# A change to a kernel

A Trainium2 kernel in raw Bass. Each change is traced through the code before it is run; then its result is given, and at the end why.

## The inputs

From the reference program:

~~~python
D_MODEL = 1024
BATCH = 1
SEQ = 1024
DEPTH = 2
DEC_BATCH = 1
DEC_SEQ = 64
PAST_LEN = 2048
CHUNK = 64
N_EVEN = (DEPTH + 1) // 2
N_ODD = DEPTH // 2
PLE_DIM = 256
D_A = D_MODEL // 2
CONV_W = 3
H_F = 8
HD_F = 64
D_F = H_F * HD_F
D_MIX = D_A + D_F
IN_COLS = 3 * D_A + 3 * D_F + H_F
IN_SPLITS = (D_A, 2 * D_A, 3 * D_A, 3 * D_A + D_F, 3 * D_A + 2 * D_F, 3 * D_A + 3 * D_F)
QBLK = 128
HD_R = 64
H_R = D_MODEL // HD_R
LORA_W = 64
LORA_A = 64
LORA_G = 128
D_FF = -(-8 * D_MODEL // (3 * 256)) * 256
NORM_EPS = 1e-6
GN_EPS = 64e-5
L2_EPS = 1e-12
NEG_INF = -1e30
RWKV_NAMES = ('r_mu', 'r_w_r', 'r_w_k', 'r_w_v', 'r_w_o', 'r_w0', 'r_w1', 'r_w2', 'r_a0', 'r_a1', 'r_a2',
              'r_g1', 'r_g2', 'r_k_k', 'r_k_a', 'r_r_k', 'r_ln_w', 'r_ln_b')
kernel_name = 'hybrid_conv_fox_rwkv7_stream_step'
~~~

The reference program's inputs, by name, type and shape:

~~~text
x_prompt: float32 [1, 1024, 1024]
x_sample: float32 [1, 64, 1024]
p_prompt: float32 [2, 1, 1024, 256]
p_sample: float32 [2, 1, 64, 256]
cache_k: float32 [1, 1, 2048, 8, 64]
cache_v: float32 [1, 1, 2048, 8, 64]
cache_logf: float32 [1, 1, 2048, 8]
state_conv: float32 [1, 1, 2, 512]
state_shift: float32 [1, 1, 1024]
state_wkv: float32 [1, 1, 16, 64, 64]
mix_norm_pre: float32 [2, 1024]
mix_norm_post: float32 [2, 1024]
ffn_norm_pre: float32 [2, 1024]
ffn_norm_post: float32 [2, 1024]
e_w_in: float32 [1, 1024, 3080]
e_b_f: float32 [1, 8]
e_conv_w: float32 [1, 3, 512]
e_w_out: float32 [1, 1024, 1024]
r_mu: float32 [1, 6, 1024]
r_w_r: float32 [1, 1024, 1024]
r_w_k: float32 [1, 1024, 1024]
r_w_v: float32 [1, 1024, 1024]
r_w_o: float32 [1, 1024, 1024]
r_w0: float32 [1, 1024]
r_w1: float32 [1, 1024, 64]
r_w2: float32 [1, 64, 1024]
r_a0: float32 [1, 1024]
r_a1: float32 [1, 1024, 64]
r_a2: float32 [1, 64, 1024]
r_g1: float32 [1, 1024, 128]
r_g2: float32 [1, 128, 1024]
r_k_k: float32 [1, 1024]
r_k_a: float32 [1, 1024]
r_r_k: float32 [1, 16, 64]
r_ln_w: float32 [1, 1024]
r_ln_b: float32 [1, 1024]
f_w_gate: float32 [2, 1024, 2816]
f_w_up: float32 [2, 1024, 2816]
f_w_down: float32 [2, 2816, 1024]
ple_norm: float32 [2, 1024]
ple_gate: float32 [2, 1024, 1024]
ple_proj: float32 [2, 256, 1024]
~~~

## The kernel

This version passes the check below. Parts that the changes do not touch are left out, as marked.

~~~python
from contextlib import ExitStack, contextmanager
import numpy as np
import concourse.bass as bass
from concourse import mybir
F32 = mybir.dt.float32
F32R = mybir.dt.float32r
BF16 = mybir.dt.bfloat16
U8 = mybir.dt.uint8
ALU = mybir.AluOpType
ACT = mybir.ActivationFunctionType
AX_X = mybir.AxisListType.X
P = 128
D = 1024
KT = D // P
SEQ, DEC, PAST = 1024, 64, 2048
PAD = 2
P0 = PAD
S0 = PAD + SEQ + PAD
T = S0 + DEC
# ... lines 20 to 23 left out
NA = DA // P
HF = 8
# ... lines 26 to 29 left out
NP_ = PLE // P
HR = 16
NPAIR = HR // 2
C = 64
NCHUNK = SEQ // C
NALL = PAST + DEC
# ... lines 36 to 42 left out
DOWN = (6, 5)
ROWS = [(qb, n0, min(P * (qb + 1), n0 + 512) - n0) for qb in range(SEQ // P) for n0 in range(0, P * (qb + 1), 512)]
COLS = [(f, kb, max(0, P * kb - 512 * f)) for f in range(2) for kb in range(4 * f + 4)]
FIRST_HALF = [sum(qb < 4 for qb, _, _ in ROWS), sum(f == 0 for f, _, _ in COLS)]
NBLK = PAST // P + 1
# ... lines 48 to 58 left out
V = {n: i for i, n in enumerate(VEC)}
# ... lines 60 to 65 left out
class Tally:
    def __init__(self, engine):
        self.engine, self.n, self.per, self.i = engine, {}, {}, None
    def val(self, name, off=0):
        base = self.n.get(name, 0) + off
        if self.per.get(name):
            return self.i * self.per[name] + base
        return base
    def some(self, name, off=0):
        return bool(self.per.get(name)) or self.n.get(name, 0) + off > 0
    def up(self, name, k=1):
        self.n[name] = self.n.get(name, 0) + k
        return self.val(name)
    @contextmanager
    def loop(self, times, **per):
        before = dict(self.n)
# ... lines 82 to 89 left out
    def unit(self):
        s = self.n.get("mm_done", 0) % 2
        return s, self.up("mm_done"), self.up(f"read{s}")
    def skip(self, units):
        for _ in range(units):
            self.unit()
# ... lines 96 to 102 left out
def build_trunk(nc, I, O, stop=99):
    ctx = ExitStack()
    with ctx:
        def sb(name, shape, dt=F32):
            return ctx.enter_context(nc.sbuf_tensor(name, shape, dt))
# ... lines 108 to 111 left out
        with ExitStack() as rounded:
            Hr, Ar, Br, Wr, TMr, DWr = (rounded.enter_context(nc.sbuf_tensor(n, shape, F32R)) for n, shape in (
                ("H_r", [P, KT, T]), ("A_r", [P, KT, T]), ("B_r", [P, NF, T]), ("W_r", [P, SLOTS, WCOLS]),
                ("TM_r", [P, 4, T]), ("DW_r", [P, 2, DOWN[0] * P])))
        H = sb("H", [P, KT, T])
        A = sb("A", [P, KT, T])
# ... lines 118 to 124 stand in the diff
        convs = sb("convs", [P, NA, 2])
        bf = sb("bf", [HF, 1])
        mub = sb("mub", [P, 6, KT])
        kab = sb("kab", [P, KT])
        eps = sb("eps", [P, 2])
        last = sb("last", [P, 2, KT])
        identb = sb("identb", [P, P], BF16)
        causb = sb("causb", [P, P + C], BF16)
        lvl = sb("lvl", [P, len(LEVELS), C], U8)
        mx = sb("mx", [P, 12])
        ps = ctx.enter_context(nc.psum_tensor("ps", [P, 8, 512], F32))
        Af = A[:, :, :].rearrange("p a n -> p (a n)")
        Bf = B[:, :, :].rearrange("p a n -> p (a n)")
        Tf = TM[:, :, :].rearrange("p a n -> p (a n)")
# ... lines 139 to 144 left out
            m = t.n.get("wh", 0)
            t.up("wh")
            return UPPER[t.stage][m % 2]
        def enter(t, stage):
            t.stage, t.n["wh"] = stage, 0
# ... lines 150 to 169 stand in the diff
        Vt = Bf[:, 16 * T:16 * T + 9 * 512].rearrange("p (b n) -> p b n", b=9)
        HEAD = [slice(0, C), slice(C, P)]
        Lb = [{n: B[:, 4 * u + j, :] for j, n in enumerate("rkwa")} for u in range(2)]
        key2 = [A[:, 0, :], A[:, 1, :]]
# ... lines 174 to 176 left out
        o_ = 0
        def part(cols):
            nonlocal o_
            o_ += NPAIR * cols
            return Bf[:, o_ - NPAIR * cols:o_].rearrange("p (a n) -> p a n", a=NPAIR)
# ... lines 182 to 197 left out
        def pieces(p, j=0):
            return sum(PIECES[:p]) + j
        def groups(p, j=0):
            return sum(GROUPS[:p]) + j
        def halves(p, f=0):
            return sum(HALVES[:p]) + f
# ... lines 204 to 208 left out
        def k(name):
            o, n = CST[name]
            return cst[:, o:o + n]
# ... lines 212 to 217 left out
        d_cum = scratch("d_cum", [HF, SEQ])
        d_cums = scratch("d_cums", [HF, NALL])
# ... lines 220 to 222 left out
        d_y = scratch("d_y", [P, KT, T])
        d_bk = scratch("d_bk", [NPAIR, P, (NCHUNK + 1) * P])
        d_ar = scratch("d_ar", [NPAIR, P, (NCHUNK + 1) * P])
        d_v = scratch("d_v", [NPAIR, P, (NCHUNK + 1) * C])
# ... lines 227 to 233 stand in the diff
                 "zi0", "zi1", "z_dup", "g_done", "g_ready", "m_init", "tok_done", "tok_read", "n_done", "n_ready", "mt_done", "mt_ready", "a_done", "a_ready", "u_done", "u_ready", "st_done", "oo_done", "oo_read", "st_read", "m_ready", "m0_ready", "y_done", "y_ready",
                 "z_done", "t_done", "m_first", "c_done", "c_ready", "c_u", "c_st", "c_in", "chunk_done", "st_ready", "state_in", "state_out", "pa_done", "pb_done",
                 "y_out0", "y_out1", "y_in", "y_used", "mid_ready", "mid_hi", "mid_split", "o_all", "l_in", "l_out", "dve_p", "act_p", "pool_p", "gn_ready"]
        S = {n: sem(n) for n in names}
# ... lines 238 to 241 left out
        def _(sp):
# ... lines 243 to 253 left out
            for j in range(KT):
                sp.dma_start(H[:, j, :], I["x"][:, j, :]).then_inc(S["x_in"], 16)
            sp.dma_start(Bf[:, 8 * T:8 * T + KT * 512], I["wv"]).then_inc(S["wv_in"], 16)
# ... lines 257 to 264 left out
            def channel_mixer(l):
# ... lines 266 to 278 left out
                sp.dma_start(B[:, 0:NP_, :], I["p"][l]).then_inc(S["p_in"], 16)
# ... lines 280 to 300 left out
        def _(pe):
# ... lines 302 to 304 left out
            def unit(chunks, xs, cols=P, rows=P, ws=None):
                s, mm, rd = t.unit()
                pe.wait_ge(S[f"read{s}"], t.val(f"read{s}", -1))
                n, total = 0, sum(chunks)
                for count in chunks:
                    w = t.n.get("chunk", 0)
                    slot = w % SLOTS
                    t.up("chunk")
                    t.up("w_used")
                    pe.wait_ge(S[f"w{slot}"], t.up(f"w{slot}", 16))
                    for j in range(count):
                        for c in range(NCH):
                            ins = nc.tensor.matmul(
                                ps[0:cols, NCH * s + c, 0:CH], W[0:rows, slot, j * cols:(j + 1) * cols],
                                xs[n][0:rows, c * CH:(c + 1) * CH], start=(n == 0), stop=(n == total - 1))
                            if j == 0 and c == 0:
                                first_use(ins)
                        n += 1
                ins.then_inc(S["mm_done"], 1)
            def split_unit(xh, xl, cols=P, arriving=False, chunks=(KT,), mids=False):
                s, mm, rd = t.unit()
                pe.wait_ge(S[f"read{s}"], t.val(f"read{s}", -1))
                k0, total = 0, sum(chunks)
                for count in chunks:
                    slot, _ = t.chunk()
                    t.up("w_used")
                    pe.wait_ge(S["wl_ready"], t.up("wl_ready"))
                    wh, wl = wh_of(t), Wr[:, slot, 0:KT * P]
                    for j in range(count):
                        k1 = k0 + j
                        if arriving:
                            pe.wait_ge(S["xl_ready"], t.up("xl_ready"))
                        if mids:
                            pe.wait_ge(S["mid_split"], t.up("mid_split"))
                        for n, (w, x) in enumerate(((wh, xh), (wh, xl), (wl, xh))):
                            for c in range(NCH):
                                ins = nc.tensor.matmul(ps[0:cols, NCH * s + c, 0:CH], w[:, j * cols:(j + 1) * cols],
                                                       x[k1][:, c * CH:(c + 1) * CH],
                                                       start=(k1 == 0 and n == 0), stop=(k1 == total - 1 and n == 2))
                                if j == 0 and n == 0 and c == 0:
                                    first_use(ins)
                    k0 += count
                ins.then_inc(S["mm_done"], 1)
# ... lines 348 to 358 left out
            def norm_direct():
# ... lines 360 to 370 left out
                pe.sem_inc(S["sq_used"], 1)
            def wait_normed():
                pe.wait_ge(S["normed"], t.up("normed", KT))
            xl, xh = ([x[:, j, :] for j in range(KT)] for x in (Ar, Hr))
# ... lines 375 to 390 left out
            for tt in range(9):
# ... lines 392 to 394 left out
                c0, n = (P0 + P * tt, P) if tt < 8 else (S0, DEC)
                for j in range(KT):
                    if tt == 0:
                        pe.wait_ge(S["xl_ready"], t.up("xl_ready"))
                    for m, (x, w) in enumerate(((xh, wvh3), (xh, wvl3), (xl, wvh3))):
                        ins = nc.tensor.matmul(ps[0:n, NCH * s, :], x[j][:, c0:c0 + n], w[:, j, :],
                                               start=(j == 0 and m == 0), stop=(j == KT - 1 and m == 2))
                ins.then_inc(S["mm_done"], 1)
            enter(t, "first")
            with t.loop(2, chunk=4, w_used=4, wl_ready=4, wh=4, mm_done=4, read0=2, read1=2, w0=16, w1=16, w2=16, w3=16):
# ... lines 405 to 412 stand in the diff
            def turn_sums():
# ... lines 414 to 435 stand in the diff
                p = NA + i
                if j == 0:
                    pe.wait_ge(S[f"kv_in{i % 3}"], 32 * (1 + i // 3))
                    if i == 0:
                        pe.wait_ge(S["qn_ready"], 1)
                        pe.wait_ge(S["cumk_in"], 16)
                pe.wait_ge(S["s_read"], pieces(p, j) - (1 if j else 0))
                pe.wait_ge(S["mb_read"], halves(p))
                n = 512 if j < NGRP - 1 else C
                keys = CK[i][:, 512 * j:512 * j + n] if j < NGRP - 1 else B[:, NA + i, S0:T]
                nc.tensor.matmul(ps[:, j % 2, 0:n], QN[:, i, :], keys, start=True, stop=False, skip_group_check=True)
                ins = nc.tensor.matmul(ps[:, j % 2, 0:n], SEL[:, i, :], cumk[:, 512 * j:512 * j + n],
# ... lines 448 to 451 left out
                ins.then_inc(S["s_done"], 1)
            def spread(p, f):
                if p < NA:
                    pe.wait_ge(S["s_read"], pieces(p, len(ROWS) if f else FIRST_HALF[0]))
                    if halves(p, f):
                        pe.wait_ge(S["mb_read"], halves(p, f))
                    for h in range(2):
                        for a in range(4):
                            col = TOP[p % 2][h][:, 4 * f + a:4 * f + a + 1]
                            ins = nc.tensor.matmul(ps[:, h, P * a:P * a + P], col.to_broadcast([P, P]), k("ident"),
                                                   start=True, stop=True)
                else:
                    pe.wait_ge(S["s_read"], pieces(p, NGRP))
                    ins = nc.tensor.matmul(ps[:, 0, 0:P], TOP[p % 2][0][:, 0:1].to_broadcast([P, P]), k("ident"),
                                           start=True, stop=True)
                ins.then_inc(S["mb_done"], 1)
            def turned(p, j):
                g = groups(p, j)
                if g >= 2:
                    pe.wait_ge(S["x_ready"], 2 * (g - 1))
# ... lines 472 to 491 left out
                ins.then_inc(S["turn_done"], 1)
            def values(p, j):
                g = groups(p, j)
                pe.wait_ge(S["e_ready"], 2 * (g + 1))
                if p < NA:
                    f, kb, c0 = COLS[j]
                    if kb == 0 and halves(p, f):
                        pe.wait_ge(S["o_read"], halves(p, f))
                    for bank in (6, 7):
                        for h, r in enumerate(HEAD):
                            w = Vt[:, kb, P * p + C * h:P * p + C * h + C] if bank == 6 else k("ones")[:, 0:C]
                            ins = nc.tensor.matmul(ps[r, bank, c0:512], w, EXP[g % 3][:, h, c0:512], start=(kb == 0),
                                                   stop=(kb == 4 * f + 3), skip_group_check=True)
                else:
                    i = p - NA
                    if j == 0:
                        pe.wait_ge(S["o_read"], halves(p))
                    for a in range(4 if j < NGRP - 1 else 1):
                        kb = 4 * j + a
                        n = P if j < NGRP - 1 else C
                        for bank in (6, 7):
                            for h, r in enumerate(HEAD):
                                w = (CV[i][:, kb, r] if j < NGRP - 1 else Vt[0:C, 8, P * i + C * h:P * i + C * h + C]) \
                                    if bank == 6 else k("ones")[0:n, 0:C]
# ... lines 516 to 529 stand in the diff
            for p in range(2 * NA):
                for j in range(GROUPS[p]):
                    if ahead(p, j):
                        turned(*ahead(p, j))
                    if p + 1 < NA:
                        if j == FIRST_HALF[0]:
                            spread(p + 1, 0)
                        scores(p + 1, j)
                        if j == len(ROWS) - 1:
                            spread(p + 1, 1)
# ... lines 540 to 545 left out
            pe.wait_ge(S["o_read"], halves(2 * NA))
# ... lines 547 to 550 left out
            def channel_mixer():
# ... lines 552 to 556 left out
                xl, xh = ([x[:, j, :] for j in range(KT)] for x in (Ar, Hr))
# ... lines 558 to 578 left out
                xh = [Br[:, NP_ + j, :] for j in range(KT)]
# ... lines 580 to 819 left out
        def _(act):
# ... lines 821 to 827 left out
            def root(scale=1.0 / D, e=0):
                s, mm, rd = t.unit()
                act.wait_ge(S["mm_done"], mm)
                nc.scalar.activation(c3(TM[:, 3, :]), pset(s), ACT.Ln, scale=scale,
                                     bias=eps[:, e:e + 1]).then_inc(S[f"read{s}"], 1)
                act.wait_ge(S[f"read{s}"], rd)
                nc.scalar.activation(TM[:, 3, :], TM[:, 3, :], ACT.Exp, scale=-0.5).then_inc(S["rs_ready"], 1)
# ... lines 835 to 839 left out
            def upper(src, dst):
                for j in range(KT):
                    act.wait_ge(S["normed"], t.up("normed"))
                    nc.scalar.activation(dst[j], src[j], ACT.Copy).then_inc(S["xh_ready"], 1)
            def upper_of_block():
                for j in range(KT):
                    nc.scalar.activation(Br[:, j, :], B[:, 8 + j, :], ACT.Copy).then_inc(S["xh_ready"], 1)
# ... lines 847 to 855 left out
            Vt = Bf[:, 16 * T:16 * T + 9 * 512].rearrange("p (b n) -> p b n", b=9)
            for tt in range(9):
                s, mm, rd = t.unit()
                act.wait_ge(S["mm_done"], mm)
                n = P if tt < 8 else DEC
                nc.scalar.activation(Vt[0:n, tt, :], ps[0:n, NCH * s, :], ACT.Copy).then_inc(S[f"read{s}"], 1)
# ... lines 862 to 869 stand in the diff
                act.wait_ge(S["mm_done"], mm)
# ... lines 871 to 889 stand in the diff
                    if p:
                        act.wait_ge(S["x_ready"], 2 * groups(p - 1, len(COLS) if f else FIRST_HALF[1]))
                    nc.scalar.activation(MB[f], ps[:, 0:2, :], ACT.Copy).then_inc(S["mb_read"], 1)
                else:
                    act.wait_ge(S["x_ready"], 2 * (groups(p - 1) if p > NA else groups(p - 1, FIRST_HALF[1])))
                    nc.scalar.activation(MBS[p % 2], ps[:, 0, 0:P], ACT.Copy).then_inc(S["mb_read"], 1)
            def exp(p, j):
                g = groups(p, j)
                if p < NA:
                    f, kb, c0 = COLS[j]
                    for h in range(2):
                        E = EXP[g % 3][:, h, c0:512]
                        act.wait_ge(S["x_ready"], 2 * g + h + 1)
                        nc.scalar.activation(E, E, ACT.Exp, scale=0.125).then_inc(S["e_ready"], 1)
                else:
                    E = Tf[:, SEQ * (g % 3):SEQ * (g % 3) + 512] if j < NGRP - 1 else Tf[0:C, SEQ * (g % 3):SEQ * (g % 3) + P]
                    act.wait_ge(S["x_ready"], 2 * g + 2)
                    nc.scalar.activation(E, E, ACT.Exp, scale=0.125).then_inc(S["e_ready"], 2)
            def total(p, f, last):
                n = 512 if p < NA else C
                act.wait_ge(S["v_done"], groups(p, last) + 1)
                if halves(p, f):
                    act.wait_ge(S["o_read"], halves(p, f))
# ... lines 913 to 919 stand in the diff
            exp(0, 1)
            for p in range(2 * NA):
                for j in range(GROUPS[p]):
                    if p + 1 < NA and j == FIRST_HALF[0]:
                        spread(p + 1, 0)
                    if p + 1 < NA and j == len(ROWS) - 1:
                        spread(p + 1, 1)
                    if NA <= p + 1 < 2 * NA and j == NGRP // 2:
                        spread(p + 1, 0)
# ... lines 929 to 934 left out
            def output_tiles(count):
                log_and_exp()
                for j in range(count):
                    s, mm, rd = t.unit()
                    act.wait_ge(S["mm_done"], mm)
                    nc.scalar.activation(c3(A[:, j, :]), pset(s), ACT.Copy).then_inc(S[f"read{s}"], 1)
# ... lines 941 to 948 left out
            def channel_mixer(l):
# ... lines 950 to 954 left out
                def mid_tiles(i, j, at, first=False):
# ... lines 956 to 963 left out
                    nc.scalar.activation(hi, TM[:, j, :], ACT.Copy).then_inc(S["mid_hi"], 1)
                    t.up("mid_hi")
                for half in range(2):
# ... lines 967 to 973 left out
                    if half == 0:
                        for j in range(KT):
# ... lines 976 to 981 left out
                            nc.scalar.activation(c3(TM[:, j % 2, :]), pset(s), ACT.Copy).then_inc(S[f"read{s}"], 1)
# ... lines 983 to 1000 left out
            act.wait_ge(S["o_read"], halves(2 * NA))
# ... lines 1002 to 1010 left out
            act.wait_ge(S["dve_p"], t.up("dve_p"))
            def mix(n):
                for kt in range(KT):
# ... lines 1014 to 1016 left out
                    nc.scalar.activation(TM[:, j, :], A[:, kt, :], ACT.Copy,
                                         scale=mub[:, n, kt:kt + 1]).then_inc(S["xn_tmp"], 1)
                    t.up("xn_tmp")
            def stage_first(func, bias):
                for n in range(KT):
# ... lines 1022 to 1027 left out
                    nc.scalar.activation(c3(B[:, 18 + j, :]), pset(s), func,
                                         bias=v1(bias, n)).then_inc(S[f"read{s}"], 1)
# ... lines 1030 to 1060 left out
            with t.loop(2, l_in0=2 * 64, l_in1=2 * 64, act_p=16, dve_p=8, mm_done=12, read0=6, read1=6, key_scaled=4,
                        key_sq=4, key_max=4, key_log=4, xs0=16, xs1=16, xs2=16, xs3=16) as i:
                for u in range(4):
                    pair, key, L = i * 4 + u, key2[u % 2], Lb[u % 2]
                    act.wait_ge(S[f"l_in{u % 2}"], t.up(f"l_in{u % 2}", 64))
                    nc.scalar.activation(key, L["k"], ACT.Copy,
                                         scale=vec[:, V["kk"], bass.ds(pair, 1)]).then_inc(S["key_scaled"], 1)
# ... lines 1068 to 1170 left out
            for i in range(NPAIR):
# ... lines 1172 to 1183 left out
                nc.scalar.activation(c3(TM[:, 2, :]), pset(s), ACT.Ln, scale=1.0 / C,
                                     bias=eps[:, 1:2]).then_inc(S[f"read{s}"], 1)
# ... lines 1186 to 1191 left out
        def _(dve):
            t = Tally(dve)
            def step(ins):
                ins.then_inc(S["dve_step"], 1)
                dve.wait_ge(S["dve_step"], t.up("dve_step"))
            def stt(out, in0, scalar, in1, op0, op1):
                return nc.vector.scalar_tensor_tensor(out=out, in0=in0, scalar=scalar, in1=in1, op0=op0, op1=op1)
# ... lines 1199 to 1215 left out
            def pre_norm(gain):
# ... lines 1217 to 1219 left out
                for j in range(KT):
                    stt(A[:, j, :], H[:, j, :], v1(gain, j), TM[:, 3, :], ALU.mult, ALU.mult).then_inc(S["normed"], 1)
                    t.up("normed")
            def split_chunk(off=0, n=KT * P):
# ... lines 1224 to 1231 left out
                nc.vector.tensor_tensor(Wr[:, slot, 0:n], w, wh, ALU.subtract).then_inc(S["wl_ready"], 1)
                t.up("wl_ready")
            def pre_norm_split(gain, xh):
# ... lines 1235 to 1238 left out
                for j in range(KT + 1):
                    if j < KT:
                        stt(A[:, j, :], H[:, j, :], v1(gain, j), TM[:, 3, :], ALU.mult, ALU.mult).then_inc(S["normed"], 1)
                        t.up("normed")
                    if j:
                        dve.wait_ge(S["xh_ready"], t.up("xh_ready"))
                        nc.vector.tensor_tensor(Ar[:, j - 1, :], A[:, j - 1, :], xh[j - 1], ALU.subtract).then_inc(S["xl_ready"], 1)
                        t.up("xl_ready")
            def output_projection(l):
# ... lines 1248 to 1251 left out
                for j in range(KT):
                    dve.wait_ge(S["xh_ready"], t.up("xh_ready"))
                    nc.vector.tensor_tensor(Br[:, 8 + j, :], B[:, 8 + j, :], Br[:, j, :], ALU.subtract).then_inc(S["xl_ready"], 1)
# ... lines 1255 to 1257 left out
            def post_norm(gain, splitting=False, summed=0):
# ... lines 1259 to 1261 left out
                for j in range(KT):
                    stt(A[:, j, :], A[:, j, :], v1(gain, j), TM[:, 3, :], ALU.mult, ALU.mult).then_inc(S["normed"], 1)
                    dve.wait_ge(S["normed"], t.up("normed"))
                    nc.vector.tensor_tensor(H[:, j, :], H[:, j, :], A[:, j, :], ALU.add).then_inc(S["h_ready"], 1)
# ... lines 1266 to 1269 left out
            nc.vector.tensor_scalar(mub[:, :, :], vec[:, V["mu0"]:V["mu0"] + 6, :], -1.0, 1.0, ALU.mult,
                                    ALU.add).then_inc(S["setup"], 1)
            nc.vector.tensor_scalar(kab[:, :], vec[:, V["ka"], :], -1.0, 1.0, ALU.mult, ALU.add).then_inc(S["setup"], 1)
            nc.vector.tensor_copy(lvl[:, :, :].rearrange("p a n -> p (a n)"), TM[:, 3, 0:len(LEVELS) * C])
            nc.vector.tensor_copy(identb[:, :], k("ident"))
            nc.vector.tensor_copy(causb[:, :], cst[:, 3 * P:4 * P + C]).then_inc(S["setup"], 1)
# ... lines 1276 to 1278 left out
            step(nc.vector.tensor_copy(wvh, wv))
            nc.vector.tensor_tensor(wvl, wv, wvh, ALU.subtract).then_inc(S["wv_ready"], 1)
# ... lines 1281 to 1283 left out
            t.skip(9)
            for c in range(2 * NA):
                t.unit()
                split_chunk(n=KT * HF if c + 2 == 2 * NA else KT * P)
            s, mm, rd = t.unit()
            dve.wait_ge(S["mm_done"], mm)
# ... lines 1290 to 1299 stand in the diff
                    dve.wait_ge(S["conv_out"], 32 * c)
                nc.vector.tensor_tensor(c3(TM[:, 1, :]), pset(s), c3(TM[:, 0, :]), ALU.mult).then_inc(S[f"read{s}"], 1)
                dve.wait_ge(S[f"read{s}"], rd)
                nc.vector.memset(TM[:, 1, 0:PAD], 0.0).then_inc(S["dve_step"], 1)
                t.up("dve_step")
                nc.vector.tensor_copy(TM[:, 1, S0 - PAD:S0], convs[:, c, :]).then_inc(S["tm_free"], 1)
                dve.wait_ge(S["tm_free"], t.up("tm_free"))
                if c < NA - 1:
                    split_chunk()
                n = T - PAD
                step(nc.vector.tensor_scalar(TM[:, 2, PAD:T], TM[:, 1, 0:n], convw[:, 0, c:c + 1], None, ALU.mult))
# ... lines 1311 to 1351 stand in the diff
                dve.wait_ge(S["s_done"], pieces(p, j) + 1)
                dve.wait_ge(S["s_read"], pieces(p, j))
                nc.vector.tensor_tensor_reduce(out=DUMP[j % 2][:, 0:n], in0=ps[:, j % 2, 0:n], in1=zcol.to_broadcast([P, n]),
                                               scale=1.0, scalar=top if j else -3e38, op0=ALU.add, op1=ALU.max,
                                               accum_out=top).then_inc(S["s_read"], 1)
            def shifted(p, j):
                g = groups(p, j)
                st = 2 + 2 * (g % 2)
                dve.wait_ge(S["turn_done"], g + 1)
                if g >= 3:
                    dve.wait_ge(S["v_done"], g - 2)
                if p < NA:
                    f, kb, c0 = COLS[j]
                    dve.wait_ge(S["mb_read"], halves(p, f) + 1)
                    for h in range(2):
                        stt(EXP[g % 3][:, h, c0:512], ps[:, st + h, c0:512], CKT[:, kb, 2 * p + h:2 * p + h + 1],
                            MB[f][:, h, c0:512], ALU.add, ALU.subtract).then_inc(S["x_ready"], 1)
                else:
# ... lines 1370 to 1372 left out
                    nc.vector.tensor_tensor(E, ps[0:n, st, 0:P * a].rearrange("p (a h n) -> p a h n", a=a, h=2),
                                            CKT[0:n, kb:kb + a, 2 * i:2 * i + 2].rearrange("p a (h n) -> p a h n", n=1)
                                            .to_broadcast([n, a, 2, C]), ALU.add).then_inc(S["x_add"], 1)
                    dve.wait_ge(S["mb_read"], halves(p) + 1)
                    dve.wait_ge(S["x_add"], g - groups(NA) + 1)
                    E = Tf[0:n, SEQ * (g % 3):SEQ * (g % 3) + P * a].rearrange("p (a n) -> p a n", a=a)
                    nc.vector.tensor_tensor(E, E, MBS[p % 2][0:n].rearrange("p (a n) -> p a n", a=1).to_broadcast([n, a, P]),
                                            ALU.subtract).then_inc(S["x_ready"], 2)
            def scaled(p, f):
                n, at = (512, P0 + 512 * f) if p < NA else (C, S0)
                dve.wait_ge(S["r_ready"], halves(p, f) + 1)
# ... lines 1384 to 1392 stand in the diff
                for j in range(GROUPS[p]):
                    if ahead(p, j):
                        shifted(*ahead(p, j))
                    if p + 1 < NA:
                        reduced(p + 1, j)
# ... lines 1398 to 1404 left out
            dve.wait_ge(S["o_read"], halves(2 * NA))
            t.up("h_in", 16)
            def channel_mixer(l):
# ... lines 1408 to 1413 left out
                def mid_tile(i, j, at, last=False):
# ... lines 1415 to 1424 left out
                    nc.vector.tensor_tensor(c3(TM[:, j, :]), pset(s), c3(TM[:, j, :]), ALU.mult).then_inc(S[f"read{s}"], 1)
                    dve.wait_ge(S[f"read{s}"], rd)
                    dve.sem_inc(S["mid_ready"], 1)
# ... lines 1428 to 1430 left out
                    nc.vector.tensor_tensor(lo, TM[:, j, :], hi, ALU.subtract).then_inc(S["mid_split"], 1)
                for half in range(2):
# ... lines 1433 to 1441 left out
                    for m in range(KT):
# ... lines 1443 to 1449 left out
                        if half:
# ... lines 1451 to 1453 left out
                            nc.vector.tensor_tensor(c3(A[:, m, :]), pset(s), c3(A[:, m, :]), ALU.add).then_inc(S[f"read{s}"], 1)
# ... lines 1455 to 1461 left out
                def ple_tiles(i, last):
                    for j in range(2):
# ... lines 1464 to 1470 left out
                        nc.vector.tensor_tensor(c3(TM[:, j, :]), pset(s), c3(TM[:, j, :]), ALU.mult).then_inc(S[f"read{s}"], 1)
                        dve.wait_ge(S[f"read{s}"], rd)
                        h = H[:, KT - 2 + j, :] if last else H[:, bass.ds(i * 2 + j, 1), :].rearrange("p a n -> p (a n)")
                        nc.vector.tensor_tensor(h, h, TM[:, j, :], ALU.add).then_inc(S["h_ready"], 1)
# ... lines 1475 to 1606 left out
            def new_state(at, g):
                st = ST[:, 4 * g:4 * g + 4, :]
                dve.wait_ge(S["st_done"], t.up("st_done"))
                nc.vector.tensor_tensor(st, half_of(PU_BANK + g, 0), st, ALU.add).then_inc(S["st_read"], 1)
                dve.wait_ge(S["st_read"], t.up("st_read"))
                nc.vector.tensor_tensor(st, st, eLC[:, 4 * g:4 * g + 4, at].to_broadcast([P, 4, C]),
                                        ALU.mult).then_inc(S["c_in"], 1)
# ... lines 1614 to 1662 left out
            def mean(i):
# ... lines 1664 to 1667 left out
                stt(c3(B[:, 6 + i % 2, :]), pset(s), -1.0 / C, c3(A[:, i, :]), ALU.mult, ALU.add).then_inc(S[f"read{s}"], 1)
                dve.wait_ge(S[f"read{s}"], rd)
                dve.sem_inc(S["mean_in"], 1)
            mean(0)
            for i in range(NPAIR):
# ... lines 1673 to 1680 left out
                stt(dev, dev, v1("lnw", i), TM[:, 2, :], ALU.mult, ALU.mult).then_inc(S["gn_used"], 1)
                dve.wait_ge(S["gn_used"], i + 1)
                step(stt(dev, dev, v1("lnb", i), vv, ALU.add, ALU.add))
                nc.vector.tensor_tensor(out, dev, gate, ALU.mult).then_inc(S["gn_ready"], 1)
            channel_mixer(1)
        @block.gpsimd
        def _(pool):
            t = Tally(pool)
            def store(dst, src):
                pool.dma_start(dst, src).then_inc(S["out_done"], 16)
                t.up("out_done", 16)
            t.skip(1)
            Vt = Bf[:, 16 * T:16 * T + 9 * 512].rearrange("p (b n) -> p b n", b=9)
            t.skip(9)
            pool.wait_ge(S["read0"], t.val("read0"))
            pool.wait_ge(S["read1"], t.val("read1"))
# ... lines 1697 to 1707 stand in the diff
                pool.dma_start(O["conv"][:, c, 2:4], TM[:, 1, T - 2:T]).then_inc(S["conv_out"], 16)
# ... lines 1709 to 1730 stand in the diff
            for i in range(NA):
                nc.gpsimd.tensor_copy(SEL[:, i, :].rearrange("p (h n) -> p h n", h=2),
                                      k("ident")[0:HF, 2 * i:2 * i + 2].rearrange("p (h n) -> p h n", n=1).to_broadcast([HF, 2, C]))
            pool.wait_ge(S["pool_step"], t.up("pool_step"))
            for h, r in enumerate(HEAD):
                ins = nc.gpsimd.tensor_copy(QN[r, :, r], B[r, 0:NA, S0:T])
            ins.then_inc(S["qn_ready"], 1)
            for i in range(2):
                pool.wait_ge(S["s_read"], pieces(2 * i + 2))
                sample_cache(i)
            pool.wait_ge(S["v_done"], groups(NA + 1))
            sample_cache(3)
            pool.wait_ge(S["v_done"], groups(2 * NA))
            pool.dma_start(H[:, :, :], I["x"]).then_inc(S["h_in"], 16)
# ... lines 1745 to 1763 left out
            def finish_y():
                pool.wait_ge(S["h_ready"], 48)
                pool.sem_inc(S["held"], 1)
                store(O["y"], H[:, :, :])
                pool.wait_ge(S["out_done"], t.val("out_done"))
            lend_h(0)
            if stop < 2:
                pool.wait_ge(S["h_ready"], 24)
                pool.sem_inc(S["held"], 1)
                store(O["y"], H[:, :, :])
                pool.wait_ge(S["out_done"], t.val("out_done"))
# ... lines 1775 to 1779 left out
            def keep(name):
                with t.loop(2, mm_done=4, read0=2, read1=2, xs0=16, xs1=16, xs2=16, xs3=16) as i:
                    for j in range(4):
                        s, mm, rd = t.unit()
                        pool.wait_ge(S[f"read{s}"], rd)
                        pool.sem_inc(S["held"], 1)
# ... lines 1786 to 1801 left out
            pool.sem_inc(S["sum_stored"], 1)
            pool.sem_inc(S["pair_stored"], 1)
            for i in range(NPAIR):
# ... lines 1805 to 1808 left out
                pool.dma_start(d_v[i, :, 0:SEQ], B[:, 18 + j, P0:P0 + SEQ]).then_inc(S[f"xv{j}"], 16)
                pool.dma_start(d_v[i, :, SEQ:SEQ + C], B[:, 18 + j, S0:T]).then_inc(S[f"xs{j}"], 16)
# ... lines 1811 to 1815 left out
                pool.sem_inc(S["sum_stored"], 1)
# ... lines 1817 to 1903 left out
def kernel(**inputs):
# ... lines 1905 to 1963 left out
    feed, ins = {}, {}
# ... lines 1965 to 1967 left out
        ins[n] = nc.dram_tensor("in_" + n, a.shape, mybir.dt.from_np(a.dtype), kind="ExternalInput").ap()
# ... lines 1969 to 1981 left out
    lf = got["logf"].T
# ... lines 1983 to 1992 left out
~~~

## The check

Each version is built for the chip and then run in the instruction-level simulator with its race detector on. The run must end, and the outputs must be finite and agree with the reference within bounds. A version can fail by a data race, a semaphore race, a deadlock, NaN or inf, wrong values, a read of memory that it has not written, or a refusal by the build. The simulator fills memory that was never written with NaN and refuses most reads of bytes that still belong to an earlier tile.

## Change 1, to the kernel above

~~~diff
--- before.py
+++ after.py
@@ -118,7 +118,7 @@
         B = sb("B", [P, NF, T])
         W = sb("W", [P, SLOTS, WCOLS])
         TM = sb("TM", [P, 4, T])
-        sb("DW", [P, 2, DOWN[0] * P])
+        DW = sb("DW", [P, 2, DOWN[0] * P])
         cst = sb("cst", [P, NCST])
         vec = sb("vec", [P, NV, KT])
         convw = sb("convw", [P, 3, NA])
@@ -150,20 +150,22 @@
         WV = KT * DA
         wv, wvl, wvh = Bf[:, 8 * T:8 * T + WV], Brf[:, 8 * T:8 * T + WV], Brf[:, 12 * T:12 * T + WV]
         Hf = H[:, :, :].rearrange("p a n -> p (a n)")
-        BIAS = [Af[:, SEQ * h:SEQ * h + SEQ] for h in range(HF)]
-        TOP = [[Af[:, HF * SEQ + 16 * b + 8 * h:HF * SEQ + 16 * b + 8 * h + 8] for h in range(2)] for b in range(2)]
+        BIAS = [Bf[:, 12 * T + SEQ * h:12 * T + SEQ * h + SEQ] if h < 2 else Af[:, SEQ * h:SEQ * h + SEQ] for h in range(HF)]
+        full, cump = Bf[0:HF, 12 * T:12 * T + NALL], Bf[0:HF, 12 * T + NALL:12 * T + NALL + SEQ]
+        DWf = DW[:, :, :].rearrange("p a n -> p (a n)")
+        o_ = 16 * T + 9 * 512
+        TOP = [[Bf[:, o_ + 16 * b + 8 * h:o_ + 16 * b + 8 * h + 8] for h in range(2)] for b in range(2)]
         QN = Af[:, HF * SEQ + 32:HF * SEQ + 32 + NA * P].rearrange("p (a n) -> p a n", a=NA)
         EXP = [Tf[:, SEQ * j:SEQ * j + SEQ].rearrange("p (h n) -> p h n", h=2) for j in range(3)]
         EXPS = [Tf[:, SEQ * j:SEQ * j + 512].rearrange("p (a h n) -> p a h n", a=4, h=2) for j in range(3)]
-        CKT = Tf[:, 3200:3200 + 8 * (8 + NBLK)].rearrange("p (k h) -> p k h", h=HF)
-        zcol = Tf[:, 3500:3501]
+        CKT = Bf[:, o_ + 32:o_ + 32 + 8 * (8 + NBLK)].rearrange("p (k h) -> p k h", h=HF)
+        zcol = Bf[:, o_ + 240:o_ + 241]
         MB = [Hf[:, SEQ * f:SEQ * f + SEQ].rearrange("p (h n) -> p h n", h=2) for f in range(2)]
         MBS = [Hf[:, 512 * b:512 * b + P] for b in range(2)]
         cumk = Hf[0:HF, 2 * SEQ:2 * SEQ + NALL]
-        o_ = 16 * T + 9 * 512
-        RTOT, DUMP, SEL = (Bf[:, o_ + 512 * j:o_ + 512 * j + 512] for j in range(3))
-        DUMP = [DUMP, Tf[:, 3600:3600 + 512]]
-        SEL = SEL[0:HF].rearrange("p (a n) -> p a n", a=NA)
+        RTOT = Bf[:, o_ + 256:o_ + 768]
+        DUMP = [DWf[:, 512 * j:512 * j + 512] for j in range(2)]
+        SEL = Bf[0:HF, o_ + 1024:o_ + 1536].rearrange("p (a n) -> p a n", a=NA)
         KV = [Af[:, 0:2 * PAST], Af[:, 2 * PAST:4 * PAST], Hf[:, 2 * SEQ + NALL:2 * SEQ + NALL + 2 * PAST], Af[:, 0:2 * PAST]]
         CK = [kv[:, 0:PAST] for kv in KV]
         CV = [kv[:, PAST:2 * PAST].rearrange("p (b n) -> p b n", b=16) for kv in KV]
@@ -227,7 +229,7 @@
         names = ["setup", "held", "x_in", "mm_done", "read0", "read1", "w_used", "wl_ready", "xh_ready", "xl_ready", "h_out", "h_in", "sq_ready", "sq_used", "rs_ready",
                  "normed", "h_ready", "pe_step", "act_step", "dve_step", "pool_step", "out_done",
                  "wv_in", "wv_ready", "v_ready", "tm_free", "ax_ready", "gate_ready", "p_in",
-                 "cum_ready", "cum_out", "cum_in", "ckt_done", "ckt_ready", "mb_done", "mb_read", "x_add", "x_ready", "v_done", "r_log", "r_ready", "qn_ready", "sel_ready", "cumk_in", "kv_in2", "kv_in3", "turn_done", "stage_in", "staged", "s_done", "s_read", "p_ready", "e_ready",
+                 "cum_ready", "cum_out", "cum_in", "lf_e", "logf_out", "ckt_done", "ckt_ready", "mb_done", "mb_read", "x_add", "x_ready", "v_done", "r_log", "r_ready", "qn_ready", "sel_ready", "cumk_in", "kv_in2", "kv_in3", "turn_done", "stage_in", "staged", "s_done", "s_read", "p_ready", "e_ready",
                  "pt_done", "pt_read", "o_done", "o_read", "ot_done", "ot_read", "bias_in0", "bias_in1", "kv_in0", "kv_in1", "attn_pair",
                  "xn_ready", "xn_tmp", "xv0", "xv1", "xv2", "xv3", "xs0", "xs1", "xs2", "xs3", "key_sq", "rk_ready", "gn_in", "dev_sq",
                  "b_out", "key_scaled", "sum_out", "pair_done", "pair_stored", "sum_stored", "rn_used", "key_max", "key_log", "key_rn", "l_in0", "l_in1", "gn_in0", "gn_in1", "mean_in", "gn_used", "shift_in", "conv_out",
@@ -405,8 +407,6 @@
                 for j in range(4):
                     split_unit(xh, xl)
             split_unit(xh, xl, cols=HF)
-            for j in range(3 * NA):
-                split_unit(xh, xl)
             def full_clock(n):
                 for _ in range(n):
                     nc.tensor.matmul(ps[:, 0, :], k("ident"), cst[:, 0:4 * P], start=True, stop=True)
@@ -414,22 +414,25 @@
                 pe.wait_ge(S["cum_ready"], 1)
                 for blk in range(8 + NBLK):
                     n = P if blk < 8 + NBLK - 1 else C
-                    cum = Tf[0:HF, NALL + P * blk:NALL + P * blk + n] if blk < 8 else Tf[0:HF, P * (blk - 8):P * (blk - 8) + n]
-                    ins = nc.tensor.matmul(ps[0:n, 2, HF * blk:HF * blk + HF], cum, k("ident")[0:HF, 0:HF], start=True, stop=True)
+                    cum = cump[:, P * blk:P * blk + n] if blk < 8 else full[:, P * (blk - 8):P * (blk - 8) + n]
+                    ins = nc.tensor.matmul(ps[0:n, 6, HF * blk:HF * blk + HF], cum, k("ident")[0:HF, 0:HF], start=True, stop=True)
                 ins.then_inc(S["ckt_done"], 1)
             def scores(p, j):
                 qb, n0, n = ROWS[j]
+                bank = 0 if p else 6
                 if pieces(p, j):
                     pe.wait_ge(S["s_read"], pieces(p, j))
-                if halves(p, int(j >= FIRST_HALF[0])):
+                else:
+                    pe.wait_ge(S["ckt_ready"], 1)
+                if p:
                     pe.wait_ge(S["mb_read"], halves(p, int(j >= FIRST_HALF[0])))
                 q, diag = P0 + P * qb, n0 + n == P * (qb + 1)
                 for h, r in enumerate(HEAD):
-                    ins = nc.tensor.matmul(ps[:, h, 0:n], B[r, p, q:q + P], B[r, NA + p, P0 + n0:P0 + n0 + n],
+                    ins = nc.tensor.matmul(ps[:, bank + h, 0:n], B[r, p, q:q + P], B[r, NA + p, P0 + n0:P0 + n0 + n],
                                            start=True, stop=not diag, skip_group_check=True)
                 if diag:
                     for h in range(2):
-                        ins = nc.tensor.matmul(ps[:, h, n - P:n], identb[:, :], causb[:, 0:P],
+                        ins = nc.tensor.matmul(ps[:, bank + h, n - P:n], identb[:, :], causb[:, 0:P],
                                                start=False, stop=True, skip_group_check=True)
                 ins.then_inc(S["s_done"], 1)
             def scores_cache(i, j):
@@ -516,14 +519,17 @@
                                 ins = nc.tensor.matmul(ps[r, bank, 0:C], w, EXPS[g % 3][0:n, a, h, :], start=(kb == 0),
                                                        stop=(kb == NBLK - 1), skip_group_check=True)
                 ins.then_inc(S["v_done"], 1)
+            for j in range(3 * NA):
+                split_unit(xh, xl)
+                if j == 2:
+                    turn_sums()
+                if j >= 3:
+                    scores(0, j - 3)
             pe.wait_ge(S["read0"], t.val("read0"))
             pe.wait_ge(S["read1"], t.val("read1"))
-            full_clock(16)
-            turn_sums()
-            for j in range(len(ROWS)):
+            for j in range(3 * NA - 3, len(ROWS)):
                 scores(0, j)
-                if j == FIRST_HALF[0] - 1:
-                    spread(0, 0)
+            spread(0, 0)
             spread(0, 1)
             turned(0, 0)
             turned(0, 1)
@@ -862,8 +868,21 @@
             with t.loop(2, mm_done=4, read0=2, read1=2) as i:
                 for j in range(4):
                     copy_unit(B[:, bass.ds(i * 4 + j, 1), :].rearrange("p a n -> p (a n)"))
-            t.skip(1)
+            def turned_sums():
+                act.wait_ge(S["ckt_done"], 1)
+                nc.scalar.activation(CKT.rearrange("p k h -> p (k h)"), ps[:, 6, 0:HF * (8 + NBLK)],
+                                     ACT.Copy).then_inc(S["ckt_ready"], 1)
+            z, e = B[0:HF, 15, :], DWf[0:HF, 0:T]
+            s, mm, rd = t.unit()
+            act.wait_ge(S[f"read{s}"], rd)
+            nc.scalar.activation(e, z, ACT.Abs).then_inc(S["act_step"], 1)
+            act.wait_ge(S["act_step"], t.up("act_step"))
+            nc.scalar.activation(e, e, ACT.Exp, scale=-1.0).then_inc(S["act_step"], 1)
+            act.wait_ge(S["act_step"], t.up("act_step"))
+            nc.scalar.activation(e, e, ACT.Ln, bias=1.0).then_inc(S["lf_e"], 1)
             for c in range(NA):
+                if c == 1:
+                    turned_sums()
                 if t.some("ax_ready"):
                     act.wait_ge(S["tm_free"], t.val("ax_ready"))
                 s, mm, rd = t.unit()
@@ -871,19 +890,6 @@
                 nc.scalar.activation(c3(TM[:, 0, :]), pset(s), ACT.Copy).then_inc(S[f"read{s}"], 1)
                 t.up("ax_ready")
                 t.skip(2)
-            z, e = B[0:HF, 15, :], Af[0:HF, 0:T]
-            act.wait_ge(S["dve_p"], t.up("dve_p"))
-            act.wait_ge(S["mm_done"], t.val("mm_done"))
-            nc.scalar.activation(e, z, ACT.Abs).then_inc(S["act_step"], 1)
-            act.wait_ge(S["act_step"], t.up("act_step"))
-            nc.scalar.activation(e, e, ACT.Exp, scale=-1.0).then_inc(S["act_step"], 1)
-            act.wait_ge(S["act_step"], t.up("act_step"))
-            nc.scalar.activation(e, e, ACT.Ln, bias=1.0).then_inc(S["act_p"], 1)
-            t.up("act_p")
-            def turned_sums():
-                act.wait_ge(S["ckt_done"], 1)
-                nc.scalar.activation(CKT.rearrange("p k h -> p (k h)"), ps[:, 2, 0:HF * (8 + NBLK)],
-                                     ACT.Copy).then_inc(S["ckt_ready"], 1)
             def spread(p, f):
                 act.wait_ge(S["mb_done"], halves(p, f) + 1)
                 if p < NA:
@@ -913,7 +919,6 @@
                 nc.scalar.activation(RTOT[:, 0:n], ps[:, 7, 0:n], ACT.Ln).then_inc(S["r_log"], 1)
                 act.wait_ge(S["r_log"], halves(p, f) + 1)
                 nc.scalar.activation(RTOT[:, 0:n], RTOT[:, 0:n], ACT.Exp, scale=-1.0).then_inc(S["r_ready"], 1)
-            turned_sums()
             spread(0, 0)
             spread(0, 1)
             exp(0, 0)
@@ -1290,10 +1295,37 @@
             nc.vector.tensor_scalar(c3(B[0:HF, 15, :]), pset(s)[0:HF], bf[:, 0:1], None,
                                     ALU.add).then_inc(S[f"read{s}"], 1)
             split_chunk()
+            lf, e = B[0:HF, 15, :], DWf[0:HF, 0:T]
+            step(nc.vector.memset(zcol, 0.0))
+            dve.wait_ge(S["lf_e"], 1)
+            step(stt(lf, lf, 0.0, e, ALU.min, ALU.subtract))
+            dve.wait_ge(S["cum_in"], t.up("cum_in", 16))
+            step(nc.vector.tensor_copy(full[:, PAST:NALL], lf[:, S0:T]))
+            nc.vector.tensor_tensor_scan(cump, lf[:, P0:P0 + SEQ], zcol[0:HF].to_broadcast([HF, SEQ]), 0.0, ALU.add,
+                                         ALU.subtract)
+            step(nc.vector.tensor_tensor_scan(full, full, zcol[0:HF].to_broadcast([HF, NALL]), 0.0, ALU.add, ALU.subtract))
+            step(nc.vector.tensor_scalar(cump, cump, -8.0, None, ALU.mult))
+            nc.vector.tensor_scalar(full, full, -8.0, None, ALU.mult).then_inc(S["cum_ready"], 1)
+            def reduced(p, j):
+                qb, n0, n = ROWS[j]
+                bank = 0 if p else 6
+                if j == 0:
+                    dve.wait_ge(S["bias_in0"], 32 * (p + 1))
+                dve.wait_ge(S["s_done"], pieces(p, j) + 1)
+                if pieces(p, j):
+                    dve.wait_ge(S["s_read"], pieces(p, j))
+                for h in range(2):
+                    top = TOP[p % 2][h][:, qb:qb + 1]
+                    ins = nc.vector.tensor_tensor_reduce(out=DUMP[h][:, 0:n], in0=ps[:, bank + h, 0:n], in1=BIAS[2 * p + h][:, n0:n0 + n],
+                                                         scale=1.0, scalar=top if n0 else -3e38, op0=ALU.add, op1=ALU.max,
+                                                         accum_out=top)
+                ins.then_inc(S["s_read"], 1)
             for c in range(NA):
                 s, mm, rd = t.unit()
                 dve.wait_ge(S[f"read{s}"], rd)
                 split_chunk()
+                if c:
+                    reduced(0, 3 * c - 3)
                 s, mm, rd = t.unit()
                 dve.wait_ge(S["mm_done"], mm)
                 if c:
@@ -1311,41 +1343,16 @@
                 step(stt(TM[:, 2, PAD:T], TM[:, 1, 1:n + 1], convw[:, 1, c:c + 1], TM[:, 2, PAD:T], ALU.mult, ALU.add))
                 step(stt(TM[:, 2, PAD:T], TM[:, 1, 2:T], convw[:, 2, c:c + 1], TM[:, 2, PAD:T], ALU.mult, ALU.add))
                 step(nc.vector.memset(TM[:, 2, 0:PAD], 0.0))
+                if c:
+                    reduced(0, 3 * c - 2)
                 s, mm, rd = t.unit()
                 dve.wait_ge(S["mm_done"], mm)
                 nc.vector.tensor_tensor(c3(B[:, 8 + c, :]), pset(s), c3(TM[:, 2, :]), ALU.mult).then_inc(S[f"read{s}"], 1)
                 dve.wait_ge(S[f"read{s}"], rd)
                 if c < NA - 1:
                     split_chunk()
-            z, e = B[0:HF, 15, :], Af[0:HF, 0:T]
-            nc.vector.memset(B[:, 12:16, 0:PAD], 0.0)
-            nc.vector.memset(B[:, 12:16, S0 - PAD:S0], 0.0).then_inc(S["dve_p"], 1)
-            t.up("dve_p")
-            dve.wait_ge(S["act_p"], t.up("act_p"))
-            lf, zero = Af[0:HF, T:2 * T], Af[0:HF, 2 * T:2 * T + NALL]
-            full, cum = Af[0:HF, 5000:5000 + NALL], Tf[0:HF, 0:NALL]
-            cump = Tf[0:HF, NALL:NALL + SEQ]
-            step(stt(lf, z, 0.0, e, ALU.min, ALU.subtract))
-            step(nc.vector.memset(zero, 0.0))
-            dve.wait_ge(S["cum_in"], t.up("cum_in", 16))
-            step(nc.vector.tensor_copy(full[:, PAST:NALL], lf[:, S0:T]))
-            nc.vector.tensor_tensor_scan(cump, lf[:, P0:P0 + SEQ], zero[:, 0:SEQ], 0.0, ALU.add, ALU.subtract)
-            step(nc.vector.tensor_tensor_scan(cum, full, zero, 0.0, ALU.add, ALU.subtract))
-            step(nc.vector.tensor_scalar(cump, cump, -8.0, None, ALU.mult))
-            nc.vector.tensor_scalar(cum, cum, -8.0, None, ALU.mult).then_inc(S["cum_ready"], 1)
-            def reduced(p, j):
-                qb, n0, n = ROWS[j]
-                if j == 0:
-                    dve.wait_ge(S["bias_in0"], 32 * (p + 1))
-                dve.wait_ge(S["s_done"], pieces(p, j) + 1)
-                if pieces(p, j):
-                    dve.wait_ge(S["s_read"], pieces(p, j))
-                for h in range(2):
-                    top = TOP[p % 2][h][:, qb:qb + 1]
-                    ins = nc.vector.tensor_tensor_reduce(out=DUMP[h][:, 0:n], in0=ps[:, h, 0:n], in1=BIAS[2 * p + h][:, n0:n0 + n],
-                                                         scale=1.0, scalar=top if n0 else -3e38, op0=ALU.add, op1=ALU.max,
-                                                         accum_out=top)
-                ins.then_inc(S["s_read"], 1)
+                if c:
+                    reduced(0, 3 * c - 1)
             def reduced_cache(p, j):
                 n = 512 if j < NGRP - 1 else C
                 top = TOP[p % 2][0][:, 0:1]
@@ -1384,9 +1391,13 @@
                 nc.vector.tensor_tensor(B[:, 12 + p % NA, at:at + n], ps[:, 6, 0:n], RTOT[:, 0:n],
                                         ALU.mult).then_inc(S["o_read"], 1)
             dve.wait_ge(S["ckt_ready"], 1)
-            for j in range(len(ROWS)):
+            for j in range(3 * NA - 3, len(ROWS)):
                 reduced(0, j)
-            nc.vector.memset(zcol, 0.0)
+            dve.wait_ge(S["s_read"], len(ROWS))
+            dve.wait_ge(S["logf_out"], 1)
+            dve.wait_ge(S["conv_out"], 32 * NA)
+            nc.vector.memset(B[:, 12:16, 0:PAD], 0.0)
+            nc.vector.memset(B[:, 12:16, S0 - PAD:S0], 0.0)
             shifted(0, 0)
             shifted(0, 1)
             for p in range(2 * NA):
@@ -1697,11 +1708,25 @@
             store(O["v_p"], Vt[:, 0:8, :])
             store(O["v_s"], Vt[0:DEC, 8, :])
             n_v = t.n["out_done"]
+            pool.dma_start(full[:, 0:PAST], I["clogf"]).then_inc(S["cum_in"], 16)
             t.skip(8)
             pool.wait_ge(S["read0"], t.val("read0"))
             pool.wait_ge(S["read1"], t.val("read1"))
             store(O["k"], B[:, 4:8, :])
             t.skip(1)
+            d_c = d_cum.rearrange("(a h) n -> a h n", h=2)
+            def bias(i):
+                for h in range(2):
+                    pool.dma_start(BIAS[2 * i + h], d_c[i:i + 1, h, :].to_broadcast([P, SEQ])).then_inc(S["bias_in0"], 16)
+            pool.wait_ge(S["cum_ready"], 1)
+            pool.dma_start(d_cum, cump).then_inc(S["cum_out"], 16)
+            pool.dma_start(d_cums, full).then_inc(S["cum_out"], 16)
+            store(O["logf"], B[0:HF, 15, :])
+            pool.wait_ge(S["cum_out"], 32)
+            pool.wait_ge(S["ckt_done"], 1)
+            bias(0)
+            pool.wait_ge(S["out_done"], t.val("out_done"))
+            pool.sem_inc(S["logf_out"], 1)
             for c in range(NA):
                 pool.wait_ge(S["tm_free"], t.up("tm_free"))
                 pool.dma_start(O["conv"][:, c, 0:2], TM[:, 1, S0 - 2 * PAD:S0 - PAD]).then_inc(S["conv_out"], 16)
@@ -1709,22 +1734,12 @@
                 t.skip(3)
             pool.wait_ge(S["conv_out"], 32 * NA)
             pool.wait_ge(S["mm_done"], t.val("mm_done"))
-            pool.dma_start(Af[0:HF, 5000:5000 + PAST], I["clogf"]).then_inc(S["cum_in"], 16)
-            pool.wait_ge(S["cum_ready"], 1)
-            store(O["logf"], Af[0:HF, T:2 * T])
-            pool.dma_start(d_cum, Tf[0:HF, NALL:NALL + SEQ]).then_inc(S["cum_out"], 16)
-            pool.dma_start(d_cums, Tf[0:HF, 0:NALL]).then_inc(S["cum_out"], 16)
-            pool.wait_ge(S["cum_out"], 32)
-            pool.wait_ge(S["out_done"], t.val("out_done"))
-            d_c = d_cum.rearrange("(a h) n -> a h n", h=2)
             def sample_cache(i):
                 pool.dma_start(CK[i], I["ck"][:, i, :]).then_inc(S[f"kv_in{i % 3}"], 16)
                 pool.dma_start(CV[i], I["cv"][:, :, i * P:i * P + P]).then_inc(S[f"kv_in{i % 3}"], 16)
-            for i in range(NA):
-                if i:
-                    pool.wait_ge(S["bias_in0"], 32 * i)
-                for h in range(2):
-                    pool.dma_start(BIAS[2 * i + h], d_c[i:i + 1, h, :].to_broadcast([P, SEQ])).then_inc(S["bias_in0"], 16)
+            for i in range(1, NA):
+                pool.wait_ge(S["bias_in0"], 32 * i)
+                bias(i)
             pool.dma_start(cumk, d_cums).then_inc(S["cumk_in"], 16)
             sample_cache(2)
             nc.gpsimd.memset(QN, 0.0).then_inc(S["pool_step"], 1)
~~~

### Trace

1. Hunks in order.
- Buffers: `DW` gets a name. `BIAS[0..1]` move from `Af` to `Bf` 12T. `full` and `cump` take `Bf[0:HF, 12T..]`. `TOP`, `CKT` and `zcol` move to `Bf` at o_, `RTOT` to o_+256, `DUMP` to `DWf`; `SEL` stays at o_+1024.
- Semaphores: `lf_e` and `logf_out` added.
- PE: `turn_sums` uses bank 6, `scores(0,·)` banks 6 and 7, interleaved with the 12 conv units; `full_clock(16)` is dropped.
- ACT: the log-forget chain moves to the z unit, `turned_sums` to c == 1.
- DVE: cumsum moves before the conv loop; three `reduced(0,·)` per c from c = 1; the row 12..15 memsets come later.
- Pool: `clogf`, `cum` and `logf` DMAs and `bias(0)` come before the conv stores; `bias(1..3)` after.

2. Space in `Bf`. T = 2+1024+2+64 = 1092. `full` covers 12T..12T+2112 and `cump` 12T+2112..12T+3136. Row 15 starts at 12T+3276, so z is clear. `BIAS[0..1]` cover 12T..12T+2048, overlapping `full` but not `cump`. At o_ = 16T+4608: TOP 0..32; CKT has 8·25 = 200 columns, 32..232; zcol 240; RTOT 256..768; SEL 1024..1536. No overlap, and the end is no further than the old one. `DWf` has 2·768 = 1536 columns; e needs 1092 and DUMP 1024. All fit.

3. Does the `clogf` DMA hit `wvh` at 12T..12T+4096 while PE reads it? PE reads it in the nine value units. Pool does `t.skip(1)`, `t.skip(9)` and waits for `read0` and `read1`, which follow those matmuls' completion, before the DMA. Closed. The DVE copy into `full[:, PAST:NALL]` follows `cum_in`, which covers the `cump` write too.

4. z chain. DVE writes `B[0:HF, 15, :]` with `.then_inc(S[f"read{s}"], 1)`; ACT waits `rd`. Abs, Exp and Ln are separated by `act_step`, and the last raises `lf_e`. DVE waits `lf_e` 1 and writes lf in place in a step. Both ACT reads and writes are finished by then. The scans read zcol, memset under `step`; both SBUF inputs start at partition 0. The in-place scan of `full` reads each element as it replaces it, as `cump` already did. Values are the same: cumulative sum times -8.

5. Who reads `full` before `bias(0)` overwrites it? Two DMAs and PE `turn_sums`. Pool waits `cum_out` 32 and `ckt_done` 1, then issues. Both readers are closed. The `logf` store reads row 15, which bias does not touch. It is held by the `out_done` wait and `logf_out`; DVE waits `logf_out` before the row 12..15 memsets.

6. PSUM banks. Units use `NCH * s + c`; 1092 columns need at least three banks of 512, and chunks of 364 give slots 0-2 and 3-5. NCH itself is not printed, but two pieces of 546 would exceed a bank, and `turned`'s old layout uses 6 and 7 for values. Banks 6 and 7 are therefore free of the units. `turn_sums` writes bank 6, ACT copies it and raises `ckt_ready`; `scores(0,0)` waits for that. Later scores wait for `s_read` = j, so each overwrite follows the DVE read. `values(0,0)` reuses 6 and 7: PE has passed `spread(0, 1)`, which waits for `s_read` 12. Closed.

7. Counts. ROWS: four of one piece and four of two, 12 in all; 3·NA = 12. PE issues scores 0..8 at j = 3..11, then `range(9, 12)`. DVE: c=1 reduces 0,1,2; c=2 3,4,5; c=3 6,7,8; then `range(9, 12)`. Equal.

8. Deadlock, first trips. DVE makes `cum_ready` before c = 0, needing `lf_e` (z only) and `cum_in`. PE runs units 0,1,2; unit 2 needs the read of unit 0, done by ACT at c = 0 with no `tm_free` wait. Then `turn_sums`, whose `cum_ready` exists. ACT at c = 1 waits `ckt_done`, then copies. PE unit 3 needs unit 1's read (DVE) and its split, made after unit 1 on DVE. `scores(0,0)` follows; DVE, after unit 3's read and the split for j=5, does `reduced(0,0)`, needing `bias_in0` 32. Pool reaches `bias(0)` with no conv wait before it. Only then does DVE wait `conv_out` 32, and Pool is by then in its conv loop.

9. Middle and last. c=2: unit 6 needs the read of unit 4, then `scores(0,3)` waits `s_read` 3, given by `reduced(0,2)` at the end of c=1, before DVE waits on unit 6. c=3: `reduced(0,8)` follows unit 11 and its read; PE `scores(0,8)` waits for `s_read` 8 from `reduced(0,7)`, which DVE issues before unit 11's read. Then PE waits `read0`/`read1`, and pieces 9..11 alternate. No cycle.

10. Q and K rows for early scores: ACT's copies raise `read0/read1`; by unit 3 PE has waited through z and conv unit 1's reads. All eight rows are written.

11. The weight high parts. `wh_of` uses `UPPER[t.stage]`, not printed, now live while `TOP`, `CKT`, `BIAS`, e and `DUMP` are written. Could it share bytes with them? Each buffer needs 1024 columns. Row 3 of TM is one candidate; the change empties it (`CKT`, `zcol` and the second `DUMP` leave). If B has 22 rows, row 21 is o_+852..o_+1944: every early name at o_ ends by o_+241, `DUMP` has left the columns below 1024, and `SEL` is written only after Pool's `mm_done` wait. That layout is consistent, but the deciding lines are left out. A buffer in `DWr` or rows 12-14 would break it; no printed line shows that.

12. Later overwrites. `BIAS[2..7]` and QN go to `Af` after Pool's `mm_done` wait, so xl is finished. `MB` in H is written after PE's spread, which follows both read waits. `shifted(0,0)` writes TM; DVE now waits `conv_out` 32·NA itself. `scaled` overwrites rows 12 and 13 after `s_read` 12, so BIAS is done.

13. Removed handshakes: one `dve_p` and one `act_p`, each with its increment, its Tally step and its wait removed on both sides, so the later `t.up` values still match. The memsets lose their increment, but later DVE increments such as `o_read` follow them in the strict FIFO. DUMP over e: e's reader was stepped. The dropped `full_clock(16)` only kept the array warm.

14. Weighing: every printed ordering closes. The riskiest new access is `bias(0)` onto `full`, closed by `pool.wait_ge(S["ckt_done"], 1)` together with `cum_out` 32. What remains is the unseen `UPPER` placement. The forecast is a pass.

Verdict before the run: it passes the check (chance of passing: 80 in 100).

### Result

The version read memory that it had not written, or went out of bounds.

~~~text
RuntimeError: Attempt to read data for psum tensor ps (id: 1) accessed memory that's partially uninitialized
~~~

## Trying a fix

The message names `ps` and a partly unwritten read, with no bank or column. In `turn_sums`, blocks 0 to 23 each write 8 columns on 128 partitions, but block 24 has `n = C`, so columns 192 to 199 are written on partitions 0 to 63 only. `turned_sums` copies 200 columns on all 128 partitions. In bank 2 the earlier units had likely written the other half; the change's `ps[0:n, 6, ...]` and `ps[:, 6, ...]` move both to a bank that nothing has likely written before. The copy must read only written words. Splitting it does that without extra PE work; the last block's printed reader takes `CKT[0:n, ...]`. The other printed reads of banks 6 and 7, in `reduced`, take exactly the columns that `scores` wrote on every partition.

~~~diff
--- before.py
+++ after.py
@@ -871,5 +871,7 @@
             def turned_sums():
                 act.wait_ge(S["ckt_done"], 1)
-                nc.scalar.activation(CKT.rearrange("p k h -> p (k h)"), ps[:, 6, 0:HF * (8 + NBLK)],
+                sums, at = CKT.rearrange("p k h -> p (k h)"), HF * (7 + NBLK)
+                nc.scalar.activation(sums[:, 0:at], ps[:, 6, 0:at], ACT.Copy)
+                nc.scalar.activation(sums[0:C, at:at + HF], ps[0:C, 6, at:at + HF],
                                      ACT.Copy).then_inc(S["ckt_ready"], 1)
             z, e = B[0:HF, 15, :], DWf[0:HF, 0:T]
~~~

The two copies read columns 0 to 191 on 128 partitions and 192 to 199 on 64, exactly what `turn_sums` wrote. `ckt_ready` still rises once, after the second copy in the same in-order queue, and the destinations are disjoint. The new risk is a left-out reader taking the upper half of block 24, which likely limits itself to `n = C`. The unprinted `UPPER` placement may still hide a race. A pass is more likely than not. Chance of passing: 80 in 100.

The patched version passed the check.

The run confirms that the unwritten words lay in this copy; the patched version was not run on a chip. The patch cures the fault: it adds one ACT instruction and no wait. "The other printed reads of banks 6 and 7, in `reduced`" is incomplete: `total` reads bank 7 and `scaled` reads bank 6, both over columns that `values` has written. That nothing wrote bank 6 earlier is a guess at left-out lines, marked likely.

## Why change 1 failed

The rule comes from the check described above: a version fails by a read of memory that it has not written, so every word that a copy takes needs a writer. On bank 2 the units protected the copy: by the trace's split of T = 1092 into three pieces, 128-partition units had filled its first 364 columns.

On a chip (not run) the wider copy would put leftover PSUM bytes in `CKT` rows 64..127 of the last block. The printed users take `CKT[0:n, kb:kb + a, ...]` beside `ps[0:n, ...]` and `Vt[0:C, 8, ...]`, so those rows appear unused and only the checker objects.

The trace in hindsight. Step 6 went wrong. It followed bank 6 for order only: "`turn_sums` writes bank 6, ACT copies it and raises `ckt_ready`". It never compared the written shape with the read shape. The same step had already found that the units leave bank 6 alone, though it credits `turned` with banks 6 and 7; in the version before the change it is `values` that writes them. Setting that beside `n = P if blk < 8 + NBLK - 1 else C` would have exposed the gap.

Step 14's "every printed ordering closes" was about order, while the fault is coverage.

Step 4 has a false aside: the scan of `full` is in place, but "as `cump` already did" is wrong. The `cump` scan reads `lf`, and the old second scan wrote `cum` from `full`. Only the multiplies by -8 were in place. The patched version keeps the in-place scan and passes, so the simulator accepts it.

Step 5 counts two DMAs as readers of `full`. Only the one to `d_cums` reads it; the one to `d_cum` reads `cump`, which `bias(0)` does not touch. The order it finds holds all the same.

To carry over. When a change moves a result to another place in PSUM or SBUF, compare partitions and columns written with those read, including any short last block, because earlier writes to the old place may have hidden a gap.
